# Two modulated transformer layers: windowed attention, spatial gating and gated feed-forward blocks

A Trainium2 kernel in Tile, and a series of changes to it. Each change is traced through the code, then its result is given.

Weights stream in as pieces of up to 1024 columns: a DMA fills a `raw` tile, the Scalar engine copies it into `hi`, the Vector engine writes the remainder into `lo`, and `mm3` multiplies with three matmuls. Pieces rotate through three `A` and two `B` slots, and some go into spare pairs listed in `pos["extra"]`. `project_out` computes 2048 output columns in two halves, adds them to `h_t` and takes statistics, while `tick` slips modulation dots and row work between the steps. The pool `mp` holds four `acc`, two `s` and two `t` tiles, which are the eight 2 KiB banks that the Trainium skill's page "PSUM — Partial Sum Buffer" gives per partition. Order comes from tracked tile dependencies, from slot release after a tile's last access, and from explicit `pin` and `tc.issue_after` edges.

## The inputs

The reference program's inputs, by name, type and shape:

~~~text
x: float32 [1, 256, 2048]
c: float32 [1, 2048]
ctx: float32 [1, 256, 2048]
c_ctx: float32 [2048]
ada_w: float32 [2, 2048, 12288]
ada_b: float32 [2, 12288]
ln_g: float32 [2, 2, 2048]
ln_b: float32 [2, 2, 2048]
na_w_qkv: float32 [1, 2048, 6144]
na_w_o: float32 [1, 2048, 2048]
na_rpb: float32 [1, 16, 15, 31]
gm_w_in: float32 [1, 2048, 4096]
gm_ln_g: float32 [1, 2048]
gm_ln_b: float32 [1, 2048]
gm_w_s: float32 [1, 16, 128, 128]
gm_b_s: float32 [1, 16, 128]
gm_w_out: float32 [1, 2048, 2048]
ffn_w_in: float32 [2, 2048, 11264]
ffn_w_out: float32 [2, 5632, 2048]
~~~

## The kernel

This version passes the check below. Parts that the changes do not touch are left out, as marked.

~~~python
from contextlib import ExitStack, nullcontext
from functools import partial
import numpy as np
import concourse.bass as bass
import concourse.tile as tile
from concourse import mybir
from concourse._compat import with_exitstack
F32 = mybir.dt.float32
F32R = mybir.dt.float32r
BF16 = mybir.dt.bfloat16
AF = mybir.ActivationFunctionType
ALU = mybir.AluOpType
AX = mybir.AxisListType
PSUM = bass.MemoryType.PSUM
P = 128
D = 2048
NT = 256
KT = D // P
NB = D // 512
DFF = 5632
FT = DFF // P
FB = DFF // 512
NH = 16
GW = 64
ROWS = NT // GW
WIN_H = 8
WIN_W = 16
ALPHA = 4 ** 0.25
EPS = 1e-5
SCALE = P ** -0.5
MASKED = -1e30
SH1, SC1, G1, SH2, SC2, G2 = range(6)
ROW_AFTER = 2.0
HK0 = 3
RAW = 5
ADA = 6
FETCH = 5
SCRATCH = 4096
BUSY = 0.3
DVE0 = 4
W0 = HK0 * P + 512
EARLY = tuple((3 + 4 * g + h, h, 4 * g) for g in range(3) for h in range(4))
EN = 4
NEXT = ((None, None), (None, 2), (3, 0), (1, None))
EARLY_END = {HK0 + h: 12 for h in range(4)}
@with_exitstack
def hybrid_kernel(ctx: ExitStack, tc: tile.TileContext, i, out):
    nc = tc.nc
    V, S, T = nc.vector, nc.scalar, nc.tensor
    outer = ctx.enter_context(tc.tile_pool(name="outer", bufs=1))
    c_col = outer.tile([P, KT, 2], F32, tag="ccol", name="c_col")
    tc.keep_in_program_order(nc.sync.dma_start(c_col, i["c_col"]))
    badj = outer.tile([P, 2, 6, KT], F32, tag="badj", name="badj")
    ident = outer.tile([P, P], F32, tag="ident", name="ident")
    eps_t = outer.tile([P, 1], F32, tag="eps", name="eps_t")
    nc.gpsimd.memset(eps_t, EPS)
    warm = outer.tile([P, 1], F32, tag="warm", name="warm")
    tc.keep_in_program_order(S.activation(warm, eps_t, AF.Silu))
    lncol = outer.tile([P, 4, 2, KT], F32, tag="lncol", name="lncol")
    cols = outer.tile([P, 2, 6, KT], F32, tag="cols", name="cols")
    cols2 = outer.tile([P, 2, 6, KT], F32, tag="cols2", name="cols2")
    dram = ctx.enter_context(tc.tile_pool(name="dram", bufs=1, space=bass.MemoryType.DRAM))
    gate = {}
    def load(src, name):
        r = outer.tile([P, 1024], F32, tag="ada", name=name, bufs=ADA)
        tc.keep_in_program_order(nc.scalar.dma_start(r, src))
        return r
    def spread(dst, src):
        nc.sync.dma_start(dst[0:1, :], src[None, :])
        nc.gpsimd.partition_broadcast(dst, dst[0:1, :])
    def pin(ins):
        return tc.keep_in_program_order(ins)
    def mm3(ps, sh, sl, mh, ml, first, last, keep=lambda ins: ins):
        keep(T.matmul(ps, sh, mh, start=first, stop=False))
        keep(T.matmul(ps, sh, ml, start=False, stop=False))
        keep(T.matmul(ps, sl, mh, start=False, stop=last))
    def split_into(hi, lo, src):
        return S.copy(hi, src), V.tensor_tensor(lo, src, hi.bitcast(F32), ALU.subtract)
    queue, ready = [], []
    pos = {"n": 0, "bufs": 2, "wide": None, "pin": True}
    def enqueue(src, name, widths=(1024, 1024), slots=(None, None)):
        off = 0
        for w, at in zip(widths, slots):
            queue.append((src[:, off : off + w], f"{name}_{off}", w, at))
            off += w
    def prefetch(k):
        while len(ready) < k and queue:
            src, name, n, at = queue.pop(0)
            raw = outer.tile([P, 1024], F32, tag="raw", name=f"r{name}", bufs=RAW)
            (pin if pos["pin"] else lambda ins: ins)(nc.sync.dma_start(raw[:, :n], src))
            if at is not None:
                hi, lo = pos["extra"][at]
                pos["lo"] = split_into(hi, lo, raw)[1].ins
                ready.append((hi, lo))
                continue
            m = pos["n"]
            pos["n"] += 1
            if pos["wide"] is not None and m % 5 > 2:
                pool, tag, bufs = pos["wide"], "B", 2
            else:
                pool, tag, bufs = outer, "A", 3
            hi = pool.tile([P, 1024], F32R, tag="hi" + tag, name=f"h{name}", bufs=bufs)
            lo = pool.tile([P, 1024], F32R, tag="lo" + tag, name=f"l{name}", bufs=bufs)
            pos["lo"] = split_into(hi[:, :n], lo[:, :n], raw[:, :n])[1].ins
            ready.append((hi, lo))
    def piece():
        prefetch(1)
        got = ready.pop(0)
        prefetch(pos["bufs"] - 1)
        return got
    def take(k):
        prefetch(k)
        got = ready[:k]
        del ready[:k]
        return got
    loaded = {}
    def dot_task(layer, t, nt, half):
        key = (layer, t, nt, half)
        def fetch():
            src = i["ada_t"][dot_index(layer, t, nt)]
            loaded[key] = load(src[:, half * 1024 : (half + 1) * 1024], f"ad{layer}{t}{nt}{half}")
        def run():
            r = loaded.pop(key)
            o = (cols2 if half else cols)[:, layer, t, :]
            pin(V.scalar_tensor_tensor(
                r, r, 1.0, c_bc[:, half * 1024 : (half + 1) * 1024], ALU.mult, ALU.mult,
                accum_out=o[:, nt : nt + 1],
            ))
            if nt == KT - 1 and half:
                o = cols[:, layer, t, :]
                V.tensor_tensor(o, o, cols2[:, layer, t, :], ALU.add)
                V.tensor_tensor(o, o, badj[:, layer, t, :], ALU.add)
        return [(layer, t), 0.5, run, fetch]
    def act_split(src, name, at=None):
        if at is not None:
            split_into(at[0], at[1], src)
            return at
        gh = outer.tile([P, NT], F32R, tag="gh", name=f"gh{name}", bufs=4)
        gl = outer.tile([P, NT], F32R, tag="gl", name=f"gl{name}", bufs=4)
        split_into(gh, gl, src)
        return gh, gl
    def row_task(layer, t):
        def run():
            ps = t_tile(f"gr{layer}{t}")
            T.transpose(ps[:KT, :P], cols[:, layer, t, :], ident)
            row = outer.tile([KT, P], F32, tag="grow", name=f"grow{layer}{t}")
            S.copy(row, ps[:KT, :P])
            d = dram.tile([KT, P], F32, tag="grow", name=f"gd{layer}{t}", bufs=4)
            nc.gpsimd.dma_start(d, row)
            g = outer.tile([P, D], F32, tag="gate", name=f"gate{layer}{t}")
# ... lines 151 to 158 left out
    def fetch_ahead():
        for t in tasks[:FETCH]:
            if t[3]:
                t[3]()
                t[3] = None
    def add_dots(layer, *ts, ks=range(KT)):
        for t in ts:
            tasks.extend(dot_task(layer, t, k, e) for k in ks for e in range(2))
    def add_row(layer, t):
        tasks.append(row_task(layer, t))
    def pop_task():
        fetch_ahead()
        tasks.pop(0)[2]()
        fetch_ahead()
    def tick(n=1.0):
        fetch_ahead()
        job = side.pop(0) if side else None
        if job:
            job()
            n *= BUSY
        state["credit"] += n * state["rate"] if tasks else 0.0
        while tasks and state["credit"] >= tasks[0][1]:
            state["credit"] -= tasks[0][1]
            pop_task()
        if not tasks:
            state["credit"] = 0.0
    def need(*keys):
        while any(t[0] in keys for t in tasks):
            pop_task()
    def pace(units):
        state["rate"] = sum(t[1] for t in tasks) / units
    for kt in range(KT):
        enqueue(i["w_kv0"][kt], f"kv{kt}", (W0,))
        for at, h, k0 in EARLY:
            if at == kt:
                enqueue(i["w_k"][h][:, k0 * P : (k0 + EN) * P], f"we{h}_{k0}", (EN * P,))
    V_AT_Q = {3 + 4 * g: g + 1 for g in range(3)}
    for h in range(NH):
        if h in EARLY_END:
            enqueue(i["w_k"][h - HK0][:, EARLY_END[h] * P :], f"wk{h}", ((KT - EARLY_END[h]) * P,))
        elif h >= HK0:
            enqueue(i["w_k"][h - HK0], f"wk{h}")
        enqueue(i["w_q"][h], f"wq{h}")
        if h in V_AT_Q:
            for kg in range(4):
                enqueue(i["w_v"][V_AT_Q[h] - 1, kg], f"wv{h}_{kg}")
    def enqueue_out(w, kts, name):
        for nh in range(2):
            for k2 in range(kts // 2):
                last = nh == 1 and k2 == kts // 2 - 1
                enqueue(w[nh, k2], f"{name}{nh}_{k2}", slots=(0, 1) if last else (None, None))
    def enqueue_ffn(layer):
        for part in range(2):
            for kg in range(4):
                enqueue(i["w_in_t"][layer, part, 0, kg], f"wt{layer}{part}{kg}", slots=NEXT[kg] if part == 0 else (None, None))
        for fb in range(1, FB):
            for part in range(2):
                for kg in range(4):
                    enqueue(i["w_in_t"][layer, part, fb, kg], f"wf{layer}{part}{fb}{kg}")
        enqueue_out(i["w_out"][layer], FT, f"wd{layer}")
    enqueue_out(i["w_o"], KT, "wo")
    enqueue_ffn(0)
    for nb in (4, 5, 6, 7, 0, 1, 2, 3):
        for kg in range(4):
            enqueue(i["w_gin"][nb, kg], f"wg{nb}{kg}", slots=NEXT[kg] if nb == 4 else (None, None))
    enqueue_out(i["w_gout"], KT, "wgo")
    enqueue_ffn(1)
    oT = outer.tile([P, NH, NT], F32, tag="xT", name="oT")
    with tc.tile_pool(name="attnX", bufs=1) as px, ExitStack() as late:
        ah = px.tile([P, KT, 512], F32R, tag="ah", name="ah")
        al = px.tile([P, KT, 512], F32R, tag="al", name="al")
        kh, kl, vt = {}, {}, {}
        early = {}
        def put_k(h, ps):
            if h in EARLY_END:
                V.tensor_tensor(early[h], ps, early[h], ALU.add)
                ps = early[h]
            kh[h] = pa.tile([P, 512], F32R, tag="kh", name=f"kh{h}", bufs=3)
            kl[h] = pa.tile([P, 512], F32R, tag="kl", name=f"kl{h}", bufs=3)
            split_into(kh[h], kl[h], ps)
        def put_v(g, tb, ps):
            if tb == 0:
                vt[g] = pa.tile([P, 4, 512], F32, tag="v", name=f"v{g}")
            S.copy(vt[g][:, tb, :], ps)
        stp = ExitStack()
        stp_pool = stp.enter_context(tc.tile_pool(name="stp", bufs=1, space=PSUM))
        with tc.tile_pool(name="st", bufs=1) as st:
            slots = [(st, "ada", 3)] * 3 + [(outer, "gate", 1)]
            def load_st(src, name, n):
                pool, tag, bufs = slots[n % 4]
                r = pool.tile([P, 2048], F32, tag=tag, name=name, bufs=bufs)
                pin(nc.sync.dma_start(r, src))
                return r
            held = {}
            def fetch(kt):
                for t in range(2):
                    src = i["ada_s"][kt - DVE0] if t and kt >= DVE0 else i["ada_p"][kt, t]
                    held[kt, t] = load_st(src, f"ap{kt}{t}", 2 * kt + t)
                load_x(kt)
            zero = st.tile([P, 512], F32, tag="zero", name="zero")
            nc.gpsimd.memset(zero, 0.0)
            c_pad = st.tile([P, KT, 32], F32, tag="cpad", name="c_pad")
            nc.gpsimd.memset(c_pad, 0.0)
            sel = st.tile([P, 2], F32, tag="sel", name="sel")
            pin(nc.scalar.dma_start(sel, i["sel"]))
            pin(nc.scalar.dma_start(badj[:, 0], i["ada_b_col"][:, 0]))
            pin(S.activation(c_pad[:, :, 0:2], c_col, AF.Silu))
            pin(S.activation(c_col, c_col, AF.Silu))
            mod = st.tile([P, 2, KT, 2], F32, tag="mod", name="mod")
            kps = [stp_pool.tile([P, 512], F32, tag=f"k{h}", name=f"kps{h}") for h in range(HK0)]
            vps = [stp_pool.tile([P, 512], F32, tag=f"v{b}", name=f"vps{b}") for b in range(4)]
            xt = {}
            c_bc = outer.tile([P, D], F32, tag="cbc", name="c_bc")
            cc_bc = oT[:, 0 : D // NT, :].rearrange("p a b -> p (a b)")
            dps = {}
            raw_c = st.tile([P, KT, 2], F32, tag="rawc", name="raw_c")
            def dot_dve(kt, t):
                r = held.pop((kt, t))
                junk = outer.tile([P, D], BF16, tag="ada", name=f"junk{kt}", bufs=ADA)
                for n, (o, bc) in enumerate(((junk, cc_bc), (r, c_bc))):
                    V.scalar_tensor_tensor(
                        o, r, 1.0, bc, ALU.mult, ALU.mult, accum_out=raw_c[:, kt, 1 - n : 2 - n]
                    )
                V.tensor_scalar(mod[:, 1, kt, :], raw_c[:, kt, :], badj[:, 0, SH1, kt : kt + 1], None, ALU.add)
            def dot(kt, t):
                if t and kt >= DVE0:
                    return dot_dve(kt, t)
                if t == 0:
                    dps[kt] = stp_pool.tile([P, 512], F32, tag="a", name=f"aps{kt}")
                r = held.pop((kt, t))
                for kk in range(KT):
                    g = 32 * (kk % 4)
                    pin(T.matmul(
                        dps[kt][g : g + 32, t * P : (t + 1) * P], c_pad[:, kk, :], r[:, kk * P : (kk + 1) * P],
                        start=kk < 4, stop=kk >= KT - 4, tile_position=(0, g),
                    ))
            def gather(kt):
                ps = dps.pop(kt)
                ts = 1 if kt >= DVE0 else 2
                row = st.tile([P, 2 * P], F32, tag="row", name=f"row{kt}", bufs=1)
                S.copy(row[:, 0 : ts * P], ps[:, 0 : ts * P])
                o = ps[:, 256:260].rearrange("p (t b) -> p t b", t=2)
                for t in range(ts):
                    pin(T.matmul(o[:, t, :], row[:, t * P : (t + 1) * P], sel, start=True, stop=True))
                for t, ada in enumerate((SC1, SH1)[:ts]):
                    V.tensor_scalar(mod[:, t, kt, :], o[:, t, :], badj[:, 0, ada, kt : kt + 1], None, ALU.add)
            def load_x(kt):
                xt[kt] = st.tile([P, 512], F32, tag="xt", name=f"xt{kt}", bufs=3)
                pin(nc.sync.dma_start(xt[kt], i["xcT"][kt]))
            def modulate(kt):
                tmp = st.tile([P, 512], F32, tag="tmp", name=f"tmp{kt}", bufs=2)
                for b in range(2):
                    sl = slice(b * 256, (b + 1) * 256)
                    S.activation(
                        tmp[:, sl], xt[kt][:, sl], AF.Identity,
                        bias=mod[:, 1, kt, b : b + 1], scale=mod[:, 0, kt, b : b + 1],
                    )
                split_into(ah[:, kt, :], al[:, kt, :], tmp)
# ... lines 317 to 321 left out
            def heat(n, width):
                for _ in range(n):
                    pin(T.matmul(vps[3][:, :width], zero[:, :P], zero[:, :width], start=True, stop=True))
# ... lines 325 to 335 left out
            for kt in range(KT):
                hi, lo = piece()
                first, last = kt == 0, kt == KT - 1
                def keys(h):
                    c = slice(h * P, (h + 1) * P)
                    mm3(kps[h], hi[:, c], lo[:, c], ah[:, kt, :], al[:, kt, :], first, last, pin)
                def values(b):
                    c, tb = slice(HK0 * P, W0), slice(b * P, (b + 1) * P)
                    mm3(vps[b], ah[:, kt, tb], al[:, kt, tb], hi[:, c], lo[:, c], first, last, pin)
                def dots(k):
                    if k < KT:
                        if k > 2:
                            fetch(k)
                        for t in range(2):
                            dot(k, t)
                def rows(k):
                    if k < KT:
                        gather(k)
# ... lines 354 to 375 left out
                for at, h, k0 in EARLY:
                    if at == kt:
                        h += HK0
                        hi, lo = piece()
                        ps = stp_pool.tile([P, 512], F32, tag="a", name=f"eps{h}{k0}")
# ... lines 381 to 396 left out
        pa = late.enter_context(tc.tile_pool(name="attnA", bufs=1))
# ... lines 398 to 402 left out
        mp = ctx.enter_context(tc.tile_pool(name="mp", bufs=1, space=PSUM))
        def acc_tile(name):
            return mp.tile([P, 512], F32, tag="acc", name=name, bufs=4)
        def s_tile(name):
            return mp.tile([P, 512], F32, tag="s", name=name, bufs=2)
        def t_tile(name):
            return mp.tile([P, 512], F32, tag="t", name=name, bufs=2)
# ... lines 410 to 414 left out
        with tc.tile_pool(name="attnB", bufs=1) as pb:
            qh, ql = {}, {}
            def advance():
                stage = pend.pop(0)
                if stage:
                    stage()
            def unit(n=1.0):
                tick(n)
                if pend:
                    advance()
            def proj_q(h):
# ... lines 426 to 434 left out
                qh[h] = pb.tile([P, NT], F32R, tag="qh", name=f"qh{h}", bufs=2)
                ql[h] = pb.tile([P, NT], F32R, tag="ql", name=f"ql{h}", bufs=2)
# ... lines 437 to 442 left out
            def proj_k(h):
                ps = acc_tile(f"kps{h}")
                k0 = EARLY_END.get(h, 0)
                for k1 in range(k0, KT, 8):
                    hi, lo = piece()
                    for kt in range(k1, min(k1 + 8, KT)):
                        c = slice((kt - k1) * P, (kt - k1 + 1) * P)
                        mm3(ps, hi[:, c], lo[:, c], ah[:, kt, :], al[:, kt, :], kt == k0, kt == KT - 1)
                    unit(2.0)
                put_k(h, ps)
# ... lines 453 to 465 left out
            def attention(h):
                pr, pt = [], []
                def scores():
                    bias = pb.tile([P, 6 * GW], F32, tag="bias", name=f"bias{h}", bufs=2)
                    nc.sync.dma_start(bias, i["bias"][h])
                    for qb in range(2):
# ... lines 472 to 476 left out
                        nm = pb.tile([P, 1], F32, tag="nm", name=f"nm{h}{qb}", bufs=4)
                        V.tensor_reduce(nm, ps, AX.X, ALU.max, negate=True)
                        sm = pb.tile([P, 1], F32, tag="sm", name=f"sm{h}{qb}", bufs=4)
                        p = pb.tile([P, 512], F32, tag="p", name=f"p{h}{qb}", bufs=2)
                        S.activation(p, ps, AF.Exp, bias=nm, accum_out=sm)
                        V.reciprocal(sm, sm)
                        S.activation(p, p, AF.Copy, scale=sm)
                        pr.append(p)
                def transpose():
                    for g2 in range(2):
                        ps = t_tile(f"pt{h}{g2}")
                        for j in range(2):
                            kb = g2 * 2 + j
                            for qb in range(2):
                                c0 = j * NT + qb * P
                                T.transpose(ps[:, c0 : c0 + P], pr[qb][:, kb * P : (kb + 1) * P], ident)
                        th = pb.tile([P, 512], F32R, tag="th", name=f"th{h}{g2}", bufs=2)
                        tl = pb.tile([P, 512], F32R, tag="tl", name=f"tl{h}{g2}", bufs=2)
                        split_into(th, tl, ps)
                        pt.append((th, tl))
                def values():
                    g, c = h // 4, (h % 4) * P
                    vh = pb.tile([P, 4, P], F32R, tag="vh", name=f"vh{h}")
                    vl = pb.tile([P, 4, P], F32R, tag="vl", name=f"vl{h}")
                    split_into(vh, vl, vt[g][:, :, c : c + P])
                    ps = t_tile(f"o{h}")
                    for kb in range(4):
                        th, tl = pt[kb // 2]
                        ks = slice((kb % 2) * NT, (kb % 2 + 1) * NT)
                        mm3(ps[:, 0:NT], vh[:, kb, :], vl[:, kb, :], th[:, ks], tl[:, ks], kb == 0, kb == 3)
                    S.copy(oT[:, h, :], ps[:, 0:NT])
                return [scores, None, transpose, values]
            for h in range(NH):
                if h >= HK0:
                    proj_k(h)
                proj_q(h)
                if h in V_AT_Q:
                    while len(pend) > 8:
                        advance()
                    proj_v(V_AT_Q[h])
            while pend:
                advance()
    need((0, SH2), (0, SC2))
    main = ctx.enter_context(tc.tile_pool(name="main", bufs=1))
    pos["wide"] = main
    pos["bufs"] = 5
    h_t = main.tile([P, 2, D], F32, tag="h", name="h_t")
    main.tile([P, 32], F32, tag="pad", name="pad_main")
    nc.sync.dma_start(h_t, i["x_tok"])
    def act_tiles(name):
        return (
            main.tile([P, KT, NT], F32R, tag="acth", name=name + "h"),
            main.tile([P, KT, NT], F32R, tag="actl", name=name + "l"),
        )
    def stats_tile(name):
        return main.tile([P, 2, NB, 6], F32, tag="st", name=f"st{name}", bufs=2)
    def statistic(b, nb, st):
        V.bn_stats(st[:, b, nb, :], h_t[:, b, nb * 512 : (nb + 1) * 512])
    def residual(ps, b, nb, g, st, name, stats=True):
        sl = slice(nb * 512, (nb + 1) * 512)
        tmp = main.tile([P, 512], F32, tag="tmp", name=f"y{name}{b}{nb}", bufs=2)
        V.tensor_tensor(tmp, ps, g[:, sl], ALU.mult)
        V.scalar_tensor_tensor(h_t[:, b, sl], h_t[:, b, sl], ALPHA, tmp, ALU.mult, ALU.add)
        if stats:
            statistic(b, nb, st)
    def moments(b, st, name, now=None):
        mv = main.tile([P, 2], F32, tag="mv", name=f"mv{name}{b}", bufs=2)
        V.bn_aggr(mv, st[:, b].rearrange("p a s -> p (a s)"))
        rs = main.tile([P, 2], F32, tag="rs", name=f"rs{name}{b}", bufs=2)
        S.activation(rs[:, 0:1], mv[:, 1:2], AF.Sqrt, bias=eps_t)
        V.reciprocal(rs[:, 0:1], rs[:, 0:1])
        if now:
            now(mv, rs)
        if name == "out":
            return mv, rs
        V.scalar_tensor_tensor(rs[:, 1:2], mv[:, 0:1], -1.0, rs[:, 0:1], ALU.mult, ALU.mult)
        return mv, rs
    def preload_sqrt(st):
        S.activation(warm, st[:, 0, 0, 0:1], AF.Sqrt)
    def normalise(t3, b, nb, rs):
        sl = slice(nb * 512, (nb + 1) * 512)
        return V.tensor_scalar(t3[:, b, sl], t3[:, b, sl], rs[:, 0:1], rs[:, 1:2], ALU.mult, ALU.add)
    def affine_tasks(t3, src, name, rs=None):
        rows = []
        def load(nb):
            rows[:] = [main.tile([P, 512], F32, tag="zt", name=f"lr{name}{nb}{n}", bufs=2) for n in range(2)]
            for n in range(2):
                nc.gpsimd.dma_start(rows[n][0:1, :], src[n, nb * 512 : (nb + 1) * 512][None, :])
            for r in rows:
                nc.gpsimd.partition_broadcast(r, r[0:1, :])
        def run(nb, b):
            def go():
                sl = slice(nb * 512, (nb + 1) * 512)
                with tc.issue_after(pos["lo"]):
                    if rs:
                        normalise(t3, b, nb, rs[b])
                    V.tensor_tensor(t3[:, b, sl], t3[:, b, sl], rows[0], ALU.mult)
                    V.tensor_tensor(t3[:, b, sl], t3[:, b, sl], rows[1], ALU.add)
                if b and nb + 1 < NB:
                    load(nb + 1)
            return go
        side.append(partial(load, 0))
        for nb in range(NB):
            side.extend([None] * 4 + [run(nb, b) for b in range(2)])
    class Modulated:
        def __init__(self, ln, layer, tsh, tsc, name):
            self.name = name
            self.ca = main.tile([P, KT], F32, tag="ca", name=f"ca{name}", bufs=2)
            self.cb = main.tile([P, KT], F32, tag="cb", name=f"cb{name}", bufs=2)
            V.tensor_tensor(self.ca, lncol[:, ln, 0, :], cols[:, layer, tsc, :], ALU.mult)
            V.tensor_tensor(self.cb, lncol[:, ln, 1, :], cols[:, layer, tsc, :], ALU.mult)
            V.tensor_tensor(self.cb, self.cb, cols[:, layer, tsh, :], ALU.add)
            self.xh = self.xl = None
            self.rs = {}
            self.mark, self.cast = [], {}
        def norm0(self, b):
            def now(mv, rs):
                z = h_t[:, b, 0:512]
                ins = V.tensor_scalar(z, z, mv[:, 0:1], rs[:, 0:1], ALU.subtract, ALU.mult)
                self.mark.append(ins.ins)
            return now
        def part(self, b, q):
# ... lines 599 to 606 left out
            tmp = main.tile([P, 4, P], F32, tag="zt", name=f"zs{name}{b}{q}", bufs=2)
# ... lines 608 to 617 left out
            self.cast[b, q] = ins[0].ins
        def first(self, b, st):
            if b == 0:
                self.xh, self.xl = act_tiles(self.name)
            self.rs[b] = moments(b, st, self.name, self.norm0(b))[1]
            for q in range(2):
                self.part(b, q)
            return self
        def rest(self):
            for b in range(2):
                for q in range(2, 4):
                    sl = slice(q * 512, (q + 1) * 512)
                    z, rs = h_t[:, b, sl], self.rs[b]
                    if b == q - 2:
                        S.activation(z, z, AF.Identity, bias=rs[:, 1:2], scale=rs[:, 0:1])
                    else:
                        normalise(h_t, b, q, rs)
            for p in range(KT // 4, KT // 2):
                ks = slice(2 * p, 2 * p + 2)
                ps = t_tile(f"zt{self.name}{p}")
                tmp = main.tile([P, 2, NT], F32, tag="zt", name=f"zs{self.name}{p}", bufs=2)
                for j in range(2):
                    kt = 2 * p + j
                    src = ps[:, j * NT : (j + 1) * NT]
                    for b in range(2):
                        T.transpose(src[:, b * P : (b + 1) * P], h_t[:, b, kt * P : (kt + 1) * P], ident)
                    ca, cb = self.ca[:, kt : kt + 1], self.cb[:, kt : kt + 1]
                    if j or p % 2 == 0:
                        S.activation(tmp[:, j, :], src, AF.Identity, bias=cb, scale=ca)
                    else:
                        V.tensor_scalar(tmp[:, j, :], src, ca, cb, ALU.mult, ALU.add)
                split_into(self.xh[:, ks, :], self.xl[:, ks, :], tmp)
    START = 4
    NEAR = 2
    HOLD = 4
    LAST = 7
    QUIET = 2
    AHEAD = 400
    def pairs(t):
        return [(t[:, 2 * n, :], t[:, 2 * n + 1, :]) for n in range(2)]
    def project_out(kts, src, key, name, finish, extra, last=False):
        st = stats_tile(name)
        hold = LAST if last else HOLD
        later = []
        for nh in range(2):
            if nh == 0:
                ps = [[acc_tile(f"po{name}{nh}{n}{b}") for b in range(2)] for n in range(2)]
            else:
                ps = [[s_tile(f"po{name}{nh}0{b}") for b in range(2)]]
                ps.append([acc_tile(f"po{name}{nh}1{b}") for b in range(2)])
            def products(kt, x, w, n, b):
                c, tb = slice(n * 512, (n + 1) * 512), slice(b * P, (b + 1) * P)
                mm3(ps[n][b], x[0][:, tb], x[1][:, tb], w[0][:, c], w[1][:, c], kt == 0, kt == kts - 1)
            def fetch(kt, n, near):
                xs = []
                for k in range(n):
                    at = None
                    if k >= near:
                        if k % 2 == 0:
                            e = outer.tile([P, 4, NT], F32R, tag="ada", name=f"e{name}{k}", bufs=ADA)
                        at = e[:, 2 * (k % 2), :], e[:, 2 * (k % 2) + 1, :]
                    xs.append(act_split(src(kt + k), f"{name}{nh}_{kt + k}", at))
                return xs, take(n)
            k0 = 0
            if nh == 1:
                xs, ws = fetch(0, START, START)
                for n in range(2):
                    for j in range(START):
                        for b in range(2):
                            products(j, xs[j], ws[j], n, b)
                k0 = START
            k1 = kts - hold if nh == 1 else kts
            for kt in range(k0, k1):
                if nh == 1 and kt == max(k1 - 9, k0):
                    pos["extra"] = extra()
                w = piece() if nh == 0 or kt < k1 - START else take(1)[0]
                x = act_split(src(kt), f"{name}{nh}_{kt}")
                for n in range(2):
                    for b in range(2):
                        products(kt, x, w, n, b)
                if nh == 1 and later:
                    with tc.issue_after(pos["lo"]):
                        later.pop(0)()
                    if not later:
                        preload_sqrt(st)
                if nh == 0 or kt < k1 - QUIET:
                    tick()
            if nh == 0:
                need(key)
                g = gate[key]
                for n in range(2):
                    for b in range(2):
                        residual(ps[n][b], b, n, g, st, name, False)
                        later.append(partial(statistic, b, n, st))
            else:
                xs, ws = fetch(k1, hold, START if last else NEAR)
                if not last:
                    prefetch(HOLD + 1)
                m = None
                for b in range(2):
                    for n in range(2):
                        for j in range(hold):
                            products(k1 + j, xs[j], ws[j], n, b)
                        with tc.high_priority(AHEAD), tc.issue_after(m.mark[0]) if m else nullcontext():
                            residual(ps[n][b], b, 2 + n, g, st, name)
                    if not last:
                        with tc.high_priority(AHEAD):
                            m = finish(b, st)
                if last:
                    for b in range(2):
                        finish(b, st)
    def block_T(m, ps, held, turn=()):
        xh, xl = m.xh, m.xl
        turn = list(turn)
        def products(k2, w, b):
            for kk in range(2):
                kt = k2 * 2 + kk
                c, tb = slice(kk * 512, (kk + 1) * 512), slice(b * P, (b + 1) * P)
                mm3(ps[b], xh[:, kt, tb], xl[:, kt, tb], w[0][:, c], w[1][:, c], kt == 0, kt == KT - 1)
        if held:
            ws = take(HOLD)
            for b in range(2):
                for k2 in range(HOLD):
                    products(k2, ws[k2], b)
            with tc.issue_after(m.cast[0, 1]), tc.issue_after(m.mark[1]):
                m.rest()
        for k2 in range(HOLD if held else 0, 8):
            with ExitStack() as behind:
                if held and k2 == HOLD:
                    behind.enter_context(tc.issue_after(m.mark[1]))
                    behind.enter_context(tc.issue_after(m.cast[0, 1]))
                w = piece()
            for b in range(2):
                products(k2, w, b)
            tick()
            if turn and k2 >= 2:
                turn.pop(0)()
    def ffn(layer, m, key, name, finish, free, last=False):
        pg = [acc_tile(f"pg{layer}{b}") for b in range(2)]
        block_T(m, pg, True)
        free.close()
        with tc.tile_pool(name=f"ffn{layer}", bufs=1) as pf:
            g0 = outer.tile([P, KT, NT], F32, tag="xT", name=f"gTa{layer}")
            pf.tile([P, 32], F32, tag="pad", name=f"pad_pf{layer}")
            g1 = pf.tile([P, KT, NT], F32, tag="gTb", name=f"gTb{layer}")
            g2 = pf.tile([P, FT - 2 * KT, NT], F32, tag="gTc", name=f"gTc{layer}")
            def gT(f, n=1):
                return (g0, g1, g2)[f // KT][:, f % KT : f % KT + n, :]
            def flip(fb, sg, f2):
                ps = t_tile(f"gt{layer}{fb}{f2}")
                for j in range(2):
                    c = (f2 * 2 + j) * P
                    for b in range(2):
                        T.transpose(ps[:, j * NT + b * P : j * NT + (b + 1) * P], sg[b][:, c : c + P], ident)
                S.copy(gT(4 * fb + 2 * f2, 2), ps)
            turn = []
            for fb in range(FB):
                if fb:
                    pg = [acc_tile(f"pg{layer}{fb}{b}") for b in range(2)]
                    block_T(m, pg, False, turn)
                sg = [pf.tile([P, 512], F32, tag="sg", name=f"sg{layer}{fb}{b}", bufs=3) for b in range(2)]
                for b in range(2):
                    S.activation(sg[b], pg[b], AF.Silu)
                pu = [acc_tile(f"pu{layer}{fb}{b}") for b in range(2)]
                block_T(m, pu, False)
                for b in range(2):
                    V.tensor_tensor(sg[b], pu[b], sg[b], ALU.mult)
                turn = [partial(flip, fb, sg, f2) for f2 in range(2)]
            side[:0] = turn
            if last:
                last_rows()
            def extra():
                e = [outer.tile([P, 4, 1024], F32R, tag="xT", name=f"extra{layer}")]
                if not last:
                    e.append(pf.tile([P, 4, 1024], F32R, tag="gTb", name=f"extrab{layer}"))
                return sum(map(pairs, e), [])
            project_out(FT, lambda f: gT(f)[:, 0, :], key, name, finish, extra, last)
    m = Modulated(0, 0, SH2, SC2, "f0")
    free = ExitStack()
    pw = free.enter_context(tc.tile_pool(name="pw", bufs=1))
    pw.tile([P, 32], F32, tag="pad", name="pad_pw")
    project_out(
        KT, lambda k: oT[:, k, :], (0, G1), "wo", m.first,
        lambda: sum((pairs(pw.tile([P, 4, 1024], F32R, tag=f"w{n}", name=f"extra_o{n}")) for n in range(2)), []),
    )
    affine_tasks(h_t, i["ln_row"][0], "a0")
    add_dots(0, G2)
    add_row(0, G2)
    add_dots(1, SH1, SC1, G1, SC2)
    add_dots(1, SH2, ks=range(KT // 2))
    pace(235)
    m2 = []
    def begin(b, st):
        if b == 0:
            need((1, SH1), (1, SC1), (1, G1), (1, SC2), (1, SH2))
            m2.append(Modulated(1, 1, SH1, SC1, "m1"))
        return m2[0].first(b, st)
    ffn(0, m, (0, G2), "d0", begin, free)
    m = m2[0]
    affine_tasks(h_t, i["ln_row"][1], "a1")
    add_row(1, G1)
    pace(12)
    free = ExitStack()
    pg = free.enter_context(tc.tile_pool(name="gm", bufs=1))
    bs = pg.tile([P, NH], F32, tag="bs", name="bs")
    nc.sync.dma_start(bs, i["b_s"])
    pg.tile([P, 16], F32, tag="pad", name="pad_gm")
    ws = pg.tile([P, NH, P], F32, tag="ws", name="ws")
    nc.sync.dma_start(ws, i["w_s"])
    vv = pg.tile([P, 2, D], F32, tag="vv", name="vv")
# ... lines 828 to 835 left out
    uT = outer.tile([P, KT, NT], F32, tag="xT", name="uT")
    us = {}
    def spatial(nb, g2):
        u = us[nb]
        tp = t_tile(f"uvt{nb}{g2}")
        sp = s_tile(f"sp{nb}{g2}")
        for j in range(2):
            g = nb * 4 + g2 * 2 + j
            c = slice((g2 * 2 + j) * P, (g2 * 2 + j + 1) * P)
            o = sp[:, j * NT : (j + 1) * NT].rearrange("p (b c) -> p b c", b=2)
            T.matmul(o, ws[:, g, :], vv[:, :, g * P : (g + 1) * P], start=True, stop=True)
            V.scalar_tensor_tensor(u[:, :, c], o, bs[:, g : g + 1], u[:, :, c], ALU.add, ALU.mult)
        for j in range(2):
            c = slice((g2 * 2 + j) * P, (g2 * 2 + j + 1) * P)
            for b in range(2):
                T.transpose(tp[:, j * NT + b * P : j * NT + (b + 1) * P], u[:, b, c], ident)
        S.copy(uT[:, nb * 4 + g2 * 2 : nb * 4 + g2 * 2 + 2, :], tp)
    for nb in range(NB):
        ps = [acc_tile(f"gu{nb}{b}") for b in range(2)]
# ... lines 855 to 857 left out
        if nb == 2:
            add_dots(1, SH2, ks=range(KT // 2, KT))
            pace(29)
        block_T(m, ps, False)
        us[nb] = pg.tile([P, 2, 512], F32, tag="u", name=f"u{nb}", bufs=2)
        for b in range(2):
            S.activation(us[nb][:, b, :], ps[b], AF.Gelu)
        if nb:
            for g2 in range(2):
                spatial(nb - 1, g2)
    side.extend((lambda: spatial(NB - 1, 0), lambda: spatial(NB - 1, 1)))
    m3 = []
    def ready_f1():
        need((1, SH2))
        m3.append(Modulated(2, 1, SH2, SC2, "f1"))
        e = pg.tile([P, 2, 1024], F32R, tag="ws", name="extra_g1")
        hl = [pg.tile([P, 1024], F32R, tag="u", name=f"extra_g{n + 2}", bufs=2) for n in range(2)]
        return pairs(pg.tile([P, 4, 1024], F32R, tag="vv", name="extra_g0")) + [(e[:, 0, :], e[:, 1, :]), tuple(hl)]
    project_out(KT, lambda k: uT[:, k, :], (1, G1), "go", lambda b, st: m3[0].first(b, st), ready_f1)
    m = m3[0]
    affine_tasks(h_t, i["ln_row"][2], "a2")
    add_dots(1, G2)
    add_row(1, G2)
    pace(160)
    lr = []
    def last_rows():
        r = main.tile([P, 2, D], F32, tag="acth", name="last_rows")
        for n in range(2):
            spread(r[:, n, :], i["ln_row"][3, n])
        lr.extend((r[:, 0, :], r[:, 1, :]))
    def store(b, st):
        mv, rs = moments(b, st, "out")
        for nb in range(NB):
            sl = slice(nb * 512, (nb + 1) * 512)
            z = h_t[:, b, sl]
            V.scalar_tensor_tensor(z, z, mv[:, 0:1], lr[0][:, sl], ALU.subtract, ALU.mult)
            V.scalar_tensor_tensor(z, z, rs[:, 0:1], lr[1][:, sl], ALU.mult, ALU.add)
            nc.sync.dma_start(out[b * P : (b + 1) * P, sl], z)
    ffn(1, m, (1, G2), "d1", store, free, True)
def dot_keys():
    keys = []
    for layer, ts in ((0, (SH2, SC2, G1, G2)), (1, (SH1, SC1, G1, SH2, SC2, G2))):
        keys += [(layer, t, nt) for t in ts for nt in range(KT)]
    return keys
DOT = {k: n for n, k in enumerate(dot_keys())}
def dot_index(layer, t, nt):
    return DOT[(layer, t, nt)]
def blocks_512(w):
    k, n = w.shape
    return w.reshape(k // 512, 4, P, n // 512, 512).transpose(3, 0, 2, 1, 4).reshape(n // 512, k // 512, P, 2048)
def halves(w):
    k = w.shape[0]
    return w.reshape(k // 256, 2, P, 2, 1024).transpose(3, 0, 2, 1, 4).reshape(2, k // 256, P, 2048)
def heads(w):
    return w.reshape(KT, P, -1, P).transpose(2, 1, 0, 3).reshape(-1, P, 2048)
def bias_layout(rpb):
    r2, c, kr, kc = np.ix_(np.arange(2), np.arange(GW), np.arange(6), np.arange(GW))
    row_rel = kr + 5 - r2
    lo = np.clip(c - WIN_W // 2, 0, GW - WIN_W)
    inside = (kc >= lo) & (kc < lo + WIN_W)
    col_rel = np.where(inside, kc - c + WIN_W - 1, 0)
    shape = (2, GW, 6, GW)
    row_rel, col_rel, inside = (np.broadcast_to(a, shape) for a in (row_rel, col_rel, inside))
    b = np.where(inside[None], rpb[:, row_rel, col_rel], np.float32(MASKED))
    return b.reshape(NH, P, 6 * GW)
def lay_out(x, c, ctx, c_ctx, ada_w, ada_b, ln_g, ln_b, na_w_qkv, na_w_o, na_rpb,
# ... lines 924 to 950 left out
    a["sel"] = np.tile(np.eye(32, 2, dtype=np.float32), (4, 1))
# ... lines 952 to 965 left out
def kernel(**inputs):
# ... lines 967 to 970 left out
    aps = {
        k: nc.dram_tensor(f"in_{k}", v.shape, mybir.dt.from_np(v.dtype), kind="ExternalInput").ap()
        for k, v in arrays.items()
    }
    out = nc.dram_tensor("out", (NT, D), F32, kind="ExternalOutput").ap()
# ... lines 976 to 980 left out
~~~

## The check

Each version is built for the chip and then run in the instruction-level simulator with its race detector on. The run must end, and the outputs must be finite and agree with the reference within bounds. A version can fail by a data race (a PSUM bank conflict among them), a semaphore race, a deadlock, NaN or inf, wrong values, a read of memory that it has not written, or a refusal by the build. The simulator fills memory that was never written with NaN and refuses most reads of bytes that still belong to an earlier tile. Tile gives a tile its slot at its first write; tiles of one tag take their slots in the order in which the code first writes them, while other ready work may be reordered; a deadlock over slots is found when the kernel is built.

## Change 1, to the kernel above

~~~diff
--- before.py
+++ after.py
@@ -41,7 +41,7 @@
 W0 = HK0 * P + 512
 EARLY = tuple((3 + 4 * g + h, h, 4 * g) for g in range(3) for h in range(4))
 EN = 4
-NEXT = ((None, None), (None, 2), (3, 0), (1, None))
+BUFS = 5
 EARLY_END = {HK0 + h: 12 for h in range(4)}
 @with_exitstack
 def hybrid_kernel(ctx: ExitStack, tc: tile.TileContext, i, out):
@@ -77,19 +77,24 @@
     def split_into(hi, lo, src):
         return S.copy(hi, src), V.tensor_tensor(lo, src, hi.bitcast(F32), ALU.subtract)
     queue, ready = [], []
-    pos = {"n": 0, "bufs": 2, "wide": None, "pin": True}
-    def enqueue(src, name, widths=(1024, 1024), slots=(None, None)):
+    pos = {"n": 0, "bufs": 2, "wide": None, "pin": True, "extra": [], "turn": 0}
+    def enqueue(src, name, widths=(1024, 1024), extra=False):
         off = 0
-        for w, at in zip(widths, slots):
-            queue.append((src[:, off : off + w], f"{name}_{off}", w, at))
+        for w in widths:
+            queue.append((src[:, off : off + w], f"{name}_{off}", w, extra))
             off += w
+    def extra_slot():
+        k = pos["turn"] % (BUFS + len(pos["extra"]))
+        pos["turn"] += 1
+        return pos["extra"][k] if k < len(pos["extra"]) else None
     def prefetch(k):
         while len(ready) < k and queue:
-            src, name, n, at = queue.pop(0)
+            src, name, n, extra = queue.pop(0)
             raw = outer.tile([P, 1024], F32, tag="raw", name=f"r{name}", bufs=RAW)
             (pin if pos["pin"] else lambda ins: ins)(nc.sync.dma_start(raw[:, :n], src))
-            if at is not None:
-                hi, lo = pos["extra"][at]
+            slot = extra_slot() if extra and pos["extra"] else None
+            if slot:
+                hi, lo = slot
                 pos["lo"] = split_into(hi, lo, raw)[1].ins
                 ready.append((hi, lo))
                 continue
@@ -205,12 +210,11 @@
     def enqueue_out(w, kts, name):
         for nh in range(2):
             for k2 in range(kts // 2):
-                last = nh == 1 and k2 == kts // 2 - 1
-                enqueue(w[nh, k2], f"{name}{nh}_{k2}", slots=(0, 1) if last else (None, None))
+                enqueue(w[nh, k2], f"{name}{nh}_{k2}", extra=True)
     def enqueue_ffn(layer):
         for part in range(2):
             for kg in range(4):
-                enqueue(i["w_in_t"][layer, part, 0, kg], f"wt{layer}{part}{kg}", slots=NEXT[kg] if part == 0 else (None, None))
+                enqueue(i["w_in_t"][layer, part, 0, kg], f"wt{layer}{part}{kg}", extra=part == 0)
         for fb in range(1, FB):
             for part in range(2):
                 for kg in range(4):
@@ -220,7 +224,7 @@
     enqueue_ffn(0)
     for nb in (4, 5, 6, 7, 0, 1, 2, 3):
         for kg in range(4):
-            enqueue(i["w_gin"][nb, kg], f"wg{nb}{kg}", slots=NEXT[kg] if nb == 4 else (None, None))
+            enqueue(i["w_gin"][nb, kg], f"wg{nb}{kg}", extra=nb == 4)
     enqueue_out(i["w_gout"], KT, "wgo")
     enqueue_ffn(1)
     oT = outer.tile([P, NH, NT], F32, tag="xT", name="oT")
@@ -519,7 +523,7 @@
     need((0, SH2), (0, SC2))
     main = ctx.enter_context(tc.tile_pool(name="main", bufs=1))
     pos["wide"] = main
-    pos["bufs"] = 5
+    pos["bufs"] = BUFS
     h_t = main.tile([P, 2, D], F32, tag="h", name="h_t")
     main.tile([P, 32], F32, tag="pad", name="pad_main")
     nc.sync.dma_start(h_t, i["x_tok"])
~~~

The change drops the fixed indices of `NEXT` and lets `extra_slot` deal entries of `pos["extra"]` in rotation to every piece enqueued with `extra=True`, including all of `enqueue_out`. Two things are to be checked: whether the pieces held at once never outnumber the `hi`/`lo` ring slots and extra pairs given to them, and whether every tile in `pos["extra"]` still owns its bytes whenever `prefetch` writes it.

`wo` sets the list at step 4 of `nh == 1`, with `ready` empty. `extra_slot` counts modulo 5 + 4 = 9, so nine consecutive dealt pieces use four pairs and five ring slots. The tail takes 4 pieces and prefetches `HOLD + 1` = 5, so the count fits.

The list holds pairs of the two `pw` tiles, and no line empties it. Turns 0 to 11 serve `wo`, 12 to 19 the first gate block. Then `free.close()` ends `pw`, and `pf` opens on its bytes. The first `wd0` piece draws turn 20, index 2: a `pw` pair, read by the first `d0` products.

A tile is released only after all its accessors. So `sg` in `pf` waits for `pw`, `pw` for those products, these for `gT(0)`, and `gT(0)` for `flip` of `sg`. `S.activation(sg[b], pg[b], AF.Silu)` never runs; two `pg` and two `pu` tiles keep the four `acc` slots, the `fb` = 1 matmuls get none, and their pieces fill `hiA` and `hiB`. `wgo` repeats the circle with `d0` pairs, but later.

Verdict: it deadlocks.

Result: the version deadlocked.

~~~text
DeadlockException: Deadlock detected!
Tile hwf0013_0_6507 (needed by I-6509, InstTensorCopy from kernel.py::78) is waiting for a slot of tag 'hiA' of pool 'outer' (bufs=3); all of that tag's slots are held by hwf0010_1024_6394, hwf0011_0_6415, hwf0011_1024_6433.
Tile pg010_6456 (needed by I-6464, InstMatmult from kernel.py::74) is waiting for a slot of tag 'acc' of pool 'mp' (bufs=4); all of that tag's slots are held by pg00_6067, pg01_6068, pu000_6281, pu001_6282.
Tile hwf0012_1024_6486 (needed by I-6488, InstTensorCopy from kernel.py::78) is waiting for a slot of tag 'hiB' of pool 'main' (bufs=2); all of that tag's slots are held by hwf0010_0_6373, hwf0012_0_6460.
[cut]
~~~

## Change 2, to the kernel above

~~~diff
--- before.py
+++ after.py
@@ -799,6 +799,7 @@
     project_out(
         KT, lambda k: oT[:, k, :], (0, G1), "wo", m.first,
         lambda: sum((pairs(pw.tile([P, 4, 1024], F32R, tag=f"w{n}", name=f"extra_o{n}")) for n in range(2)), []),
+        (0, KT // 2),
     )
     affine_tasks(h_t, i["ln_row"][0], "a0")
     add_dots(0, G2)
@@ -873,7 +874,7 @@
         e = pg.tile([P, 2, 1024], F32R, tag="ws", name="extra_g1")
         hl = [pg.tile([P, 1024], F32R, tag="u", name=f"extra_g{n + 2}", bufs=2) for n in range(2)]
         return pairs(pg.tile([P, 4, 1024], F32R, tag="vv", name="extra_g0")) + [(e[:, 0, :], e[:, 1, :]), tuple(hl)]
-    project_out(KT, lambda k: uT[:, k, :], (1, G1), "go", lambda b, st: m3[0].first(b, st), ready_f1)
+    project_out(KT, lambda k: uT[:, k, :], (1, G1), "go", lambda b, st: m3[0].first(b, st), ready_f1, (0, KT // 2))
     m = m3[0]
     affine_tasks(h_t, i["ln_row"][2], "a2")
     add_dots(1, G2)
~~~

The change passes the tuple `(0, KT // 2)` as the seventh positional argument of the two `project_out` calls named `wo` and `go`. Two things are to be checked: whether the pieces and activation tiles that `fetch(k1, hold, ...)` takes fit their slots under the resulting `hold`, and whether every entry of `later` has run before `finish` reads `st`.

The seventh parameter is `last=False`, so the tuple becomes a true `last`: `hold` is 7 and `k1` is 16 - 7 = 9. Step 4 runs `extra()` and `piece()`, which leaves pieces 5 to 8 for steps 5 to 8. `fetch(k1, hold, ...)` then takes pieces 9 to 15. Only 14 and 15 carry slot indices, 0 and 1; the other five use the 3 + 2 ring slots. Activations 0 to 3 fill the four `gh` and `gl` slots, and 4 to 6 need two of six `ada` slots. `need` has drained the dots that these calls wait for, and the next `add_dots` stands after each call. So everything fits.

`later` receives four entries. The loop now runs steps 4 to 8 and pops one entry per step, so the fourth runs at step 7. The `residual` calls add the statistics for `nb` 2 and 3. With `last` true, both `finish` calls follow both `b` passes, so `st` is complete, and `m.mark` has two entries before `block_T` uses `m.mark[1]`.

Verdict: it passes the check.

Result: the version passed the check.

## Change 3, to the kernel above

~~~diff
--- before.py
+++ after.py
@@ -681,6 +681,7 @@
             k0 = 0
             if nh == 1:
                 xs, ws = fetch(0, START, START)
+                prefetch(pos["bufs"] - START)
                 for n in range(2):
                     for j in range(START):
                         for b in range(2):
~~~

The change adds `prefetch(pos["bufs"] - START)` after the first `fetch` of the second half in `project_out`, ahead of its products. Two things are to be checked: whether the `hiA`/`hiB` and `loA`/`loB` slots hold the pieces in `ws` together with those prefetched, and whether no piece with a slot index is prefetched before `pos["extra"]` holds the tiles meant for it.

At the end of `nh == 0`, `piece()` has left `pos["bufs"] - 1` = 4 pieces in `ready`, and `fetch(0, START, START)` takes all four. The new line loads 5 - 4 = 1 more, piece 4 of the half. `m % 5 > 2` deals five consecutive ring pieces as three `A` and two `B`, for `hi` and `lo` alike. Four in `ws` and one ahead fill exactly five slots. The fifth was last held by the final piece of `nh == 0`, whose products are issued earlier, so its release waits on nothing in the second half. At step 4 `piece()` pops the loaded piece and loads 5 to 8, after the products of `ws`.

`enqueue_out` gives indices only where `last` is true: pieces 14 and 15 of 16, or 42 and 43 of 44. Piece 4 carries `None`. `extra()` runs at step 4 for 16 steps and at step 31 or 28 for 44, while the indexed pieces are first loaded by `fetch(k1, hold, ...)`, at step 12, 40 or 37. Each index therefore finds its tile.

Verdict: it passes the check.

Result: the version passed the check.

## Change 4, on top of change 2

~~~diff
--- before.py
+++ after.py
@@ -41,7 +41,7 @@
 W0 = HK0 * P + 512
 EARLY = tuple((3 + 4 * g + h, h, 4 * g) for g in range(3) for h in range(4))
 EN = 4
-NEXT = ((None, None), (None, 2), (3, 0), (1, None))
+BUFS = 5
 EARLY_END = {HK0 + h: 12 for h in range(4)}
 @with_exitstack
 def hybrid_kernel(ctx: ExitStack, tc: tile.TileContext, i, out):
@@ -77,19 +77,24 @@
     def split_into(hi, lo, src):
         return S.copy(hi, src), V.tensor_tensor(lo, src, hi.bitcast(F32), ALU.subtract)
     queue, ready = [], []
-    pos = {"n": 0, "bufs": 2, "wide": None, "pin": True}
-    def enqueue(src, name, widths=(1024, 1024), slots=(None, None)):
+    pos = {"n": 0, "bufs": 2, "wide": None, "pin": True, "extra": [], "turn": 0}
+    def enqueue(src, name, widths=(1024, 1024), extra=False):
         off = 0
-        for w, at in zip(widths, slots):
-            queue.append((src[:, off : off + w], f"{name}_{off}", w, at))
+        for w in widths:
+            queue.append((src[:, off : off + w], f"{name}_{off}", w, extra))
             off += w
+    def extra_slot():
+        k = pos["turn"] % (BUFS + len(pos["extra"]))
+        pos["turn"] += 1
+        return pos["extra"][k] if k < len(pos["extra"]) else None
     def prefetch(k):
         while len(ready) < k and queue:
-            src, name, n, at = queue.pop(0)
+            src, name, n, extra = queue.pop(0)
             raw = outer.tile([P, 1024], F32, tag="raw", name=f"r{name}", bufs=RAW)
             (pin if pos["pin"] else lambda ins: ins)(nc.sync.dma_start(raw[:, :n], src))
-            if at is not None:
-                hi, lo = pos["extra"][at]
+            slot = extra_slot() if extra and pos["extra"] else None
+            if slot:
+                hi, lo = slot
                 pos["lo"] = split_into(hi, lo, raw)[1].ins
                 ready.append((hi, lo))
                 continue
@@ -205,12 +210,11 @@
     def enqueue_out(w, kts, name):
         for nh in range(2):
             for k2 in range(kts // 2):
-                last = nh == 1 and k2 == kts // 2 - 1
-                enqueue(w[nh, k2], f"{name}{nh}_{k2}", slots=(0, 1) if last else (None, None))
+                enqueue(w[nh, k2], f"{name}{nh}_{k2}", extra=True)
     def enqueue_ffn(layer):
         for part in range(2):
             for kg in range(4):
-                enqueue(i["w_in_t"][layer, part, 0, kg], f"wt{layer}{part}{kg}", slots=NEXT[kg] if part == 0 else (None, None))
+                enqueue(i["w_in_t"][layer, part, 0, kg], f"wt{layer}{part}{kg}", extra=part == 0)
         for fb in range(1, FB):
             for part in range(2):
                 for kg in range(4):
@@ -220,7 +224,7 @@
     enqueue_ffn(0)
     for nb in (4, 5, 6, 7, 0, 1, 2, 3):
         for kg in range(4):
-            enqueue(i["w_gin"][nb, kg], f"wg{nb}{kg}", slots=NEXT[kg] if nb == 4 else (None, None))
+            enqueue(i["w_gin"][nb, kg], f"wg{nb}{kg}", extra=nb == 4)
     enqueue_out(i["w_gout"], KT, "wgo")
     enqueue_ffn(1)
     oT = outer.tile([P, NH, NT], F32, tag="xT", name="oT")
@@ -519,7 +523,7 @@
     need((0, SH2), (0, SC2))
     main = ctx.enter_context(tc.tile_pool(name="main", bufs=1))
     pos["wide"] = main
-    pos["bufs"] = 5
+    pos["bufs"] = BUFS
     h_t = main.tile([P, 2, D], F32, tag="h", name="h_t")
     main.tile([P, 32], F32, tag="pad", name="pad_main")
     nc.sync.dma_start(h_t, i["x_tok"])
@@ -655,7 +659,7 @@
     AHEAD = 400
     def pairs(t):
         return [(t[:, 2 * n, :], t[:, 2 * n + 1, :]) for n in range(2)]
-    def project_out(kts, src, key, name, finish, extra, last=False):
+    def project_out(kts, src, key, name, finish, extra, ahead, last=False, due=None):
         st = stats_tile(name)
         hold = LAST if last else HOLD
         later = []
@@ -681,16 +685,20 @@
             k0 = 0
             if nh == 1:
                 xs, ws = fetch(0, START, START)
+                prefetch(pos["bufs"] - START)
                 for n in range(2):
                     for j in range(START):
                         for b in range(2):
                             products(j, xs[j], ws[j], n, b)
+                if due:
+                    due()
                 k0 = START
             k1 = kts - hold if nh == 1 else kts
             for kt in range(k0, k1):
-                if nh == 1 and kt == max(k1 - 9, k0):
-                    pos["extra"] = extra()
-                w = piece() if nh == 0 or kt < k1 - START else take(1)[0]
+                if (nh, kt) == ahead:
+                    pos["extra"], pos["turn"] = extra(), 0
+                pos["bufs"] = min(pos["bufs"] + 1, BUFS + len(pos["extra"]))
+                w = piece()
                 x = act_split(src(kt), f"{name}{nh}_{kt}")
                 for n in range(2):
                     for b in range(2):
@@ -711,8 +719,8 @@
                         later.append(partial(statistic, b, n, st))
             else:
                 xs, ws = fetch(k1, hold, START if last else NEAR)
-                if not last:
-                    prefetch(HOLD + 1)
+                prefetch(pos["bufs"] - hold)
+                pos["bufs"] = BUFS
                 m = None
                 for b in range(2):
                     for n in range(2):
@@ -752,6 +760,8 @@
             tick()
             if turn and k2 >= 2:
                 turn.pop(0)()
+        if held:
+            pos["extra"] = []
     def ffn(layer, m, key, name, finish, free, last=False):
         pg = [acc_tile(f"pg{layer}{b}") for b in range(2)]
         block_T(m, pg, True)
@@ -791,7 +801,7 @@
                 if not last:
                     e.append(pf.tile([P, 4, 1024], F32R, tag="gTb", name=f"extrab{layer}"))
                 return sum(map(pairs, e), [])
-            project_out(FT, lambda f: gT(f)[:, 0, :], key, name, finish, extra, last)
+            project_out(FT, lambda f: gT(f)[:, 0, :], key, name, finish, extra, (1, FT - 12), last)
     m = Modulated(0, 0, SH2, SC2, "f0")
     free = ExitStack()
     pw = free.enter_context(tc.tile_pool(name="pw", bufs=1))
@@ -868,13 +878,14 @@
                 spatial(nb - 1, g2)
     side.extend((lambda: spatial(NB - 1, 0), lambda: spatial(NB - 1, 1)))
     m3 = []
-    def ready_f1():
+    def due_f1():
         need((1, SH2))
         m3.append(Modulated(2, 1, SH2, SC2, "f1"))
+    def ready_f1():
         e = pg.tile([P, 2, 1024], F32R, tag="ws", name="extra_g1")
         hl = [pg.tile([P, 1024], F32R, tag="u", name=f"extra_g{n + 2}", bufs=2) for n in range(2)]
         return pairs(pg.tile([P, 4, 1024], F32R, tag="vv", name="extra_g0")) + [(e[:, 0, :], e[:, 1, :]), tuple(hl)]
-    project_out(KT, lambda k: uT[:, k, :], (1, G1), "go", lambda b, st: m3[0].first(b, st), ready_f1, (0, KT // 2))
+    project_out(KT, lambda k: uT[:, k, :], (1, G1), "go", lambda b, st: m3[0].first(b, st), ready_f1, (0, KT // 2), due=due_f1)
     m = m3[0]
     affine_tasks(h_t, i["ln_row"][2], "a2")
     add_dots(1, G2)
~~~

The change deals `pos["extra"]` in rotation, sets it at the step named by `ahead`, lets `pos["bufs"]` grow with it, empties it after a held `block_T`, and moves the `f1` setup into `due_f1`. Two things are to be checked: whether pieces held at once never exceed ring slots plus extra pairs, and whether the tiles that `extra()` replaces have had all their reads issued by the `ahead` step.

In `wo` the list is set at step 8 of `nh == 0`, and `pos["bufs"]` goes 6, 7, 8, 9 over steps 8 to 11. Pieces 12 to 15 take the four pairs and 16 to 20 the five ring slots, so step 12 holds nine pieces in nine places. The turn counts modulo 9, so every later run of nine splits five and four. The second half holds 4 + 5, and so does the tail. With the two pairs of `d1` the depth is 7, `hold` is 7 and the tail prefetches none. The held `block_T` empties the list before `free.close()`.

`wo` opens fresh tags in `pw`. `d0` replaces `g0` and `g1`, rows 0 to 31, at step 32, after the last read at step 31. `go` replaces `ws`, `vv` and `u` at step 8. `affine_tasks` queued 1 + 4 × 6 = 25 entries, the `nb` loop ticks 4 × 8 = 32 times, so the last two `spatial` calls run at steps 0 and 1. `due_f1` fills `m3` before `finish` reads it.

Verdict: it passes the check.

Result: the version passed the check.

## Change 5, on top of change 4

~~~diff
--- before.py
+++ after.py
@@ -685,7 +685,6 @@
             k0 = 0
             if nh == 1:
                 xs, ws = fetch(0, START, START)
-                prefetch(pos["bufs"] - START)
                 for n in range(2):
                     for j in range(START):
                         for b in range(2):
~~~

The change removes the `prefetch(pos["bufs"] - START)` that follows the first `fetch` of the second half in `project_out`. Two things are to be checked: whether the following `piece()` calls still return the pieces in the order that the products need, within the available slots, and whether `pos["lo"]` names a suitable earlier split when `later` is issued after it.

`ready` is a first-in list and `queue` is popped from the front, so pieces arrive in enqueue order whenever `prefetch` runs. In `wo` the depth is 9, so `nh == 0` leaves pieces 0 to 7; `fetch(0, START, START)` takes four and leaves 4 to 7. Step 4 pops 4 and `prefetch(8)` loads 8 to 12: pieces 4 to 12 are nine, in five ring slots and four pairs. Each place was last used nine pieces earlier, by a piece no later than 3, whose products are already issued. In `d0` and `d1` the depth is 5: `ready` is empty after the fetch, and step 4 loads piece 4 and then 5 to 8, five pieces in five ring slots.

`later.pop(0)()` at step 4 follows `piece()` in the code, so `pos["lo"]` is the split of piece 12, or of piece 8 in `d0` and `d1`. That split waits for its `raw` DMA and for products of piece 3 or earlier. None of these reads the statistics, which take `h_t` from the first half's `residual`, so the edge closes no circle.

Verdict: it passes the check.

Result: the version passed the check.

## Change 6, on top of change 4

~~~diff
--- before.py
+++ after.py
@@ -659,7 +659,8 @@
     AHEAD = 400
     def pairs(t):
         return [(t[:, 2 * n, :], t[:, 2 * n + 1, :]) for n in range(2)]
-    def project_out(kts, src, key, name, finish, extra, ahead, last=False, due=None):
+    def project_out(kts, src, key, name, finish, extra, ahead, last=False):
+        pos["extra"] = []
         st = stats_tile(name)
         hold = LAST if last else HOLD
         later = []
@@ -690,8 +691,6 @@
                     for j in range(START):
                         for b in range(2):
                             products(j, xs[j], ws[j], n, b)
-                if due:
-                    due()
                 k0 = START
             k1 = kts - hold if nh == 1 else kts
             for kt in range(k0, k1):
@@ -878,14 +877,13 @@
                 spatial(nb - 1, g2)
     side.extend((lambda: spatial(NB - 1, 0), lambda: spatial(NB - 1, 1)))
     m3 = []
-    def due_f1():
+    def ready_f1():
         need((1, SH2))
         m3.append(Modulated(2, 1, SH2, SC2, "f1"))
-    def ready_f1():
         e = pg.tile([P, 2, 1024], F32R, tag="ws", name="extra_g1")
         hl = [pg.tile([P, 1024], F32R, tag="u", name=f"extra_g{n + 2}", bufs=2) for n in range(2)]
         return pairs(pg.tile([P, 4, 1024], F32R, tag="vv", name="extra_g0")) + [(e[:, 0, :], e[:, 1, :]), tuple(hl)]
-    project_out(KT, lambda k: uT[:, k, :], (1, G1), "go", lambda b, st: m3[0].first(b, st), ready_f1, (0, KT // 2), due=due_f1)
+    project_out(KT, lambda k: uT[:, k, :], (1, G1), "go", lambda b, st: m3[0].first(b, st), ready_f1, (0, KT // 2))
     m = m3[0]
     affine_tasks(h_t, i["ln_row"][2], "a2")
     add_dots(1, G2)
~~~

The change empties `pos["extra"]` at the start of `project_out`, removes the `due` hook, and moves `need((1, SH2))` and the `f1` `Modulated` into `ready_f1`, run at the `ahead` step. Two things are to be checked: whether `cols`, `ca` and `cb` are complete and free for `Modulated` at that earlier step, and whether no later piece relies on the entries that the new reset discards.

`ready_f1` now runs wholly at step 8 of `nh == 0` in `go`. Its `need((1, SH2))` pops tasks until none with that key remains, and the last one adds `cols2` and `badj` into `cols`. `begin` had already required `(1, SC2)`. `Modulated` reads `cols` after those writes. The `ca` and `cb` tags have two slots each; `f0` and `m1` came first, so `f1` takes the slots of `f0`, whose last readers were issued in layer 0's held block. `m3` is filled before `finish` indexes it in `nh == 1`.

The reset replaces the list object only. A piece in `ready` carries its own `(hi, lo)`, so it loses nothing. The held `block_T` still empties the list before any piece of the next `enqueue_out` is loaded, so until the `ahead` step the list is empty, `extra and pos["extra"]` is false, and `min(pos["bufs"] + 1, BUFS + len(pos["extra"]))` stays 5, so at most five pieces meet five ring slots. The `wt` pieces of part 0 and the `wg` pieces of `nb == 4` are dealt from a list that `project_out` itself set, and are consumed before the next `project_out` begins. No later piece misses an entry.

Verdict: it passes the check.

Result: the version passed the check.
